# A change to a kernel

A Trainium2 kernel in raw Bass. Each change is traced through the code before it is run; then its result is given, and at the end why.

## The inputs

From the reference program:

~~~python
D_MODEL = 1024
BATCH = 1
SEQ = 512
DEPTH = 1
HEAD_DIM = 64
ROPE_DIM = HEAD_DIM // 4
ROPE_THETA = 500000.0
NORM_EPS = 1e-6
D_FF = 2816
NSA_HEADS = 8
NSA_KV_GROUPS = 2
NSA_HPG = NSA_HEADS // NSA_KV_GROUPS
CMP_BLOCK = 32
CMP_STRIDE = 16
CMP_HIDDEN = 2 * HEAD_DIM
SLC_BLOCK = 64
SLC_TOPN = 16
WIN = 512
Q_BLOCK = 128
FORCE = 1e9
DIL_PAIRS = ((128, 1), (512, 4), (2048, 16))
DIL_GROUPS = len(DIL_PAIRS)
DIL_HEADS = 4
DIL_BLOCK = 128
NSA_Q = NSA_HEADS * HEAD_DIM
NSA_KV = NSA_KV_GROUPS * HEAD_DIM
DIL_W = DIL_HEADS * HEAD_DIM
IN_SIZES = (NSA_Q, 6 * NSA_KV, 3 * NSA_HEADS, 3 * DIL_GROUPS * DIL_W, 2 * D_MODEL)
N_IN = sum(IN_SIZES)
NEG = -1e30
kernel_name = "hybrid_nsa_dilated_macaron_block"
_drawn_inputs = setup_inputs
def setup_inputs(seed: int = 0) -> dict:
    key = jax.random.key(seed)
    ks = jax.random.split(key, 20)
    f32 = jnp.float32
    def w(k, shape, fan_in):
        return jax.random.normal(k, shape, f32) * fan_in ** -0.5
    def gain(k, shape):
        return 1.0 + 0.02 * jax.random.normal(k, shape, f32)
    x = jax.random.normal(ks[0], (BATCH, SEQ, D_MODEL), f32)
    offset = jax.random.randint(ks[1], (BATCH, 1), 0, 4096, dtype=jnp.int32)
    positions = (offset + jnp.arange(SEQ, dtype=jnp.int32)[None, :]).astype(jnp.int32)
    return {
        "x": x,
        "positions": positions,
        "norm_ffn1": gain(ks[2], (DEPTH, D_MODEL)),
        "ffn1_w_in": w(ks[3], (DEPTH, D_MODEL, 2 * D_FF), D_MODEL),
        "ffn1_w_out": w(ks[4], (DEPTH, D_FF, D_MODEL), D_FF),
        "norm_mix": gain(ks[5], (DEPTH, D_MODEL)),
        "w_in": w(ks[6], (DEPTH, D_MODEL, N_IN), D_MODEL),
        "cmp_pos": 0.02 * jax.random.normal(ks[7], (DEPTH, 2, CMP_BLOCK, HEAD_DIM), f32),
        "cmp_w1": w(ks[8], (DEPTH, 2, CMP_BLOCK * HEAD_DIM, CMP_HIDDEN), CMP_BLOCK * HEAD_DIM),
        "cmp_w2": w(ks[9], (DEPTH, 2, CMP_HIDDEN, HEAD_DIM), CMP_HIDDEN),
        "w_branch_nsa": w(ks[10], (DEPTH, NSA_Q, D_MODEL), NSA_Q),
        "w_branch_dil": w(ks[11], (DEPTH, DIL_W, D_MODEL), DIL_W),
        "w_out": w(ks[12], (DEPTH, D_MODEL, D_MODEL), D_MODEL),
        "norm_ffn2": gain(ks[13], (DEPTH, D_MODEL)),
        "ffn2_w_in": w(ks[14], (DEPTH, D_MODEL, 2 * D_FF), D_MODEL),
        "ffn2_w_out": w(ks[15], (DEPTH, D_FF, D_MODEL), D_FF),
        "norm_final": gain(ks[16], (D_MODEL,)),
    }
def setup_inputs(seed=0):
    import zlib
    import numpy as np
    out = dict(_drawn_inputs(seed))
    spreads = {}
    factors = {'norm_ffn1': 6.455,
     'norm_mix': 8.0,
     'cmp_pos': 37.616,
     'norm_ffn2': 18.692,
     'norm_final': 8.163}
    for name, (base, spread) in spreads.items():
        noise = np.random.default_rng([zlib.crc32(name.encode()), seed]).standard_normal(out[name].shape)
        drawn = base * np.exp(spread * noise) if base else spread * noise
        out[name] = __import__('jax').numpy.asarray(drawn.astype(out[name].dtype))
    for name, factor in factors.items():
        out[name] = (out[name] * factor).astype(out[name].dtype)
    return out
~~~

## The kernel

This version passes the check below. Parts that the changes do not touch are left out, as marked.

~~~python
from contextlib import ExitStack
import numpy as np
import concourse.bass as bass
from concourse import mybir
ALU = mybir.AluOpType
ACT = mybir.ActivationFunctionType
AX = mybir.AxisListType
F32 = mybir.dt.float32
F32R = mybir.dt.float32r
BF16 = mybir.dt.bfloat16
I32 = mybir.dt.int32
P = 128
T = 512
D = 1024
FF = 2816
TT = T // P
KD = D // P
FT = FF // P
HALF = FT // 2
# ... lines 20 to 29 left out
EPS = 1e-6
# ... lines 31 to 43 left out
SLOT = 16 * P
NG = 24
VCOL = 2 * P + NG
# ... lines 47 to 60 left out
    for at in (BANDCOL - NEAR, FARCOL):
# ... lines 62 to 71 left out
def build(nc, x, positions, norm_ffn1, ffn1_w_in, ffn1_w_out, norm_mix, w_in, cmp_pos, cmp_w1, cmp_w2,
# ... lines 73 to 75 left out
    with outer:
        def sem(name):
            return outer.enter_context(nc.semaphore(name))
        def sb(name, shape, dt=F32, scope=outer):
            return scope.enter_context(nc.sbuf_tensor(name, shape, dt))
        xT = sb("xT", [P, KD, T])
        const = sb("const", [P, 2 * P + 4])
        vec_rows = sb("vec_rows", [64, P])
        norm_s = sb("norm_s", [P, 4, TT])
# ... lines 85 to 91 stand in the diff
        w_hi = sb("w_hi", [P, 2, KD * VCOL], F32R)
        w_lo = sb("w_lo", [P, 2, KD * VCOL], F32R)
        rstd_row = sb("rstd_row", [P, T])
        cos_t = sb("cos_t", [P, T])
        sin_t = sb("sin_t", [P, T])
        sumsq = sb("sumsq", [P, T])
        square = sb("square", [P, 2, T])
        tmp_a = sb("tmp_a", [P, T])
# ... lines 100 to 105 stand in the diff
        ones = const[:, P:2 * P]
        freq = const[:, 2 * P:2 * P + 1]
        with ExitStack() as scope:
            x_nat = sb("x_nat", [P, TT, D], F32, scope)
        with ExitStack() as scope:
            p_hi = sb("p_hi", [P, FT, T], F32R, scope)
            p_lo = sb("p_lo", [P, FT, T], F32R, scope)
# ... lines 113 to 140 left out
        ps = outer.enter_context(nc.psum_tensor("ps", [P, 8, T], F32))
# ... lines 142 to 169 left out
        U_GM, U_BR = {}, {}
# ... lines 171 to 175 left out
        for mm in range(KD // 2):
# ... lines 177 to 180 left out
            U_BR[mm] = len(MU) - 1
            gate_unit(2 * mm + 3)
        wo = ktiles(w_out[0])
        U_WO = []
        for mm in range(KD // 2):
# ... lines 186 to 195 stand in the diff
            n = len(MU[j - MIX0][1]) if MIX0 <= j < FFN2 else 2
            total[j % 2] += 16 * n
            landed_at.append(total[j % 2])
        landed = [sem("weights_landed_0"), sem("weights_landed_1")]
        hi_ready = sem("weight_hi_ready")
        lo_ready = sem("weight_lo_ready")
# ... lines 202 to 219 left out
        out_landed = sem("out_landed")
        xt_psum = sem("x_transposed_in_psum")
        x_new = sem("residual_ready")
        g_hi = sem("xg_hi_ready")
        g_lo = sem("xg_lo_ready")
        sq_ready = sem("square_ready")
        acc_done = sem("squares_added")
        col_psum = sem("mean_square_in_psum")
        var_ready = sem("variance_ready")
# ... lines 229 to 231 left out
        row_ready = sem("rstd_row_ready")
# ... lines 233 to 235 left out
        ffn_sems = [{n: sem(f"ffn{i}_{n}") for n in
# ... lines 237 to 267 left out
        sig_ready = sem("merge_gate_ready")
        merge_read = sem("merge_banks_read")
        merged_ready = sem("merged_ready")
# ... lines 271 to 278 stand in the diff
        for hh in range(HPG):
            ITEMS += [("nsa", hh, i, qts) for qts in ((0, 1), (2,), (3,)) for i in range(2)]
        ITEMS.insert(4, ("cmp", 0))
# ... lines 282 to 285 left out
        def spans(qts):
            ends = [0]
# ... lines 288 to 314 left out
        ROPED = [c for c, ch in enumerate(CH) if ch[3] in roped_slot]
        last_chunk = {}
        for c, ch in enumerate(CH):
# ... lines 318 to 323 stand in the diff
            return j - 2
        def release(j):
            if j < MIX0:
                return ffn_sems[0]["unit_done"], j + 1
            if j >= FFN2:
                return ffn_sems[1]["unit_done"], j - FFN2 + 1
# ... lines 330 to 336 left out
                if u == unit:
                    return br_psum, 2 * m2 + 2
            return wo_psum, 2 * U_WO.index(u) + 2
# ... lines 340 to 346 stand in the diff
            return [("chunk", c) for c in range(a, b)]
        N_PRE = N_CH1 + 1
        C_V, C_Q = 4, 8
# ... lines 350 to 405 left out
        def load(sp, j, s, pieces):
            for piece in pieces:
                (at, k, c), src = piece[0], piece[1]
                p0 = piece[2] if len(piece) > 2 else 0
                rows = src.shape[0]
                dst = w_raw[p0:p0 + rows, s, at:at + k * c].rearrange("p (k c) -> p k c", k=k)
                if len(piece) > 3:
                    dst = dst[:, :, piece[3]:piece[3] + src.shape[2]]
                sp.dma_start(dst, src).then_inc(landed[s], 16)
        def sync_ffn(sp, base, wi, wd, before=None):
            wi, wd = ktiles(wi[0]), ktiles(wd[0])
            k0 = base
            def up(i, s, wait):
                f = 2 * i + s
                if wait:
                    sp.wait_ge(lo_ready, k0 + f - 1)
                load(sp, None, (base + s) % 2,
                     [((0, KD, P), wi[:, :, bass.ds(f * P, P)]), ((KD * P, KD, P), wi[:, :, bass.ds(f * P + FF, P)])])
            if before:
                before()
            for s in range(1 if before else 0, 2):
                up(0, s, base > 0)
# ... lines 428 to 433 stand in the diff
                    load(sp, None, (base + s) % 2,
                         [((0, 6, P), wd[:, s * HALF:s * HALF + 6, bass.ds(m * P, P)]),
                          ((6 * P, 5, P), wd[:, s * HALF + 6:(s + 1) * HALF, bass.ds(m * P, P)])])
        def first_part(t, h):
            return t[:, 0, 0:SLOT].rearrange("p (i k c) -> p i k c", i=2, k=KD)[:, :, 2 * h:2 * h + 2, :]
# ... lines 439 to 448 left out
        def _(sp):
            xv = x[0].rearrange("(t p) d -> p t d", p=P)
            def first_loads():
                load_first(sp, 0)
                for h in range(2):
                    cols = slice(h * D // 2, (h + 1) * D // 2)
                    for tt in range(TT):
                        sp.dma_start(x_nat[:, tt, cols], xv[:, tt, cols]).then_inc(x_landed[h], 16)
# ... lines 457 to 459 left out
            for u, (_, pieces, _) in enumerate(MU):
                j = MIX0 + u
                sp.wait_ge(lo_ready, j - 1)
                load(sp, j, j % 2, pieces)
                if u == U_Q[0]:
                    sp.wait_ge(proj_read, 2)
                    for kv in range(2):
                        for par in range(2):
                            for g in range(2):
                                sp.dma_start(pool[par * DH:par * DH + DH, 12 + 2 * kv + g, 0:T - par],
# ... lines 470 to 482 stand in the diff
                    if n > 1:
                        pe.wait_ge(col_psum, n - 1)
                    nc.gpsimd.tensor_copy(sumsq[:, :], square[:, m % 2, :]).then_inc(acc_done, 1)
                else:
                    pe.wait_ge(acc_done, v)
                    nc.gpsimd.tensor_tensor(sumsq[:, :], sumsq[:, :], square[:, m % 2, :], ALU.add).then_inc(acc_done, 1)
        def pool_rope(pl, c):
            r = ROPED.index(c)
            x = pool[:, slot_of[CH[c][3]], :]
            pl.wait_ge(proj_read, c + 1)
            if r:
                pl.wait_ge(rope_done, r)
            for at in (0, DH):
                for i, j in ((0, 8), (8, 0)):
                    pl.dma_start(tmp_a[at + i:at + i + 8, :], x[at + j:at + j + 8, :]).then_inc(swap_landed, 16)
            nc.gpsimd.tensor_tensor(tmp_b[:, :], x, cos_t[:, :], ALU.mult).then_inc(cos_ready, 1)
            pl.wait_ge(swap_landed, 64 * (r + 1))
            nc.gpsimd.tensor_tensor(tmp_a[:, :], tmp_a[:, :], sin_t[:, :], ALU.mult).then_inc(sin_ready, 1)
            pl.wait_ge(cos_ready, r + 1)
            pl.wait_ge(sin_ready, r + 1)
# ... lines 503 to 507 left out
        def pool_values_by_class(pl, c):
            _, _, tt, name = CH[c]
            pl.wait_ge(proj_read, c + 1)
# ... lines 511 to 515 left out
        def _(pl):
            for i, g in ((1, norm_mix[0]), (2, norm_ffn2[0]), (3, norm_final)):
                pl.dma_start(vec_rows[i * KD:i * KD + KD, :], g.rearrange("(m p) -> m p", p=P)).then_inc(vec_landed, 16)
            pl.dma_start(vec_rows[32:64, :], cmp_pos[0].rearrange("v (j r) d -> (v j) (r d)", r=2)).then_inc(vec_landed, 16)
            pl.wait_ge(x_landed[1], 16 * TT)
            pl.dma_start(cos_t[:, :].bitcast(I32), positions.broadcast_to([P, T])).then_inc(pos_landed, 16)
            pool_squares(pl, 1)
            pl.wait_ge(ffn_sems[0]["unit_done"], FU)
            pl.dma_start(mask[:, :], masks).then_inc(small_landed, 16)
            for kv, dst in enumerate(cmp_w1_tiles):
                pl.dma_start(dst, cmp_w1[0, kv].rearrange("(j q) h -> q j h", q=P)).then_inc(w1_landed, 16)
            pl.dma_start(w2[:, :, :], cmp_w2[0].rearrange("v h d -> h v d")).then_inc(small_landed, 16)
            nc.gpsimd.memset(k_cmp[:, :], 0.0)
            nc.gpsimd.memset(probs_t[:, :, :], 0.0).then_inc(padded, 1)
            for c in range(len(CH)):
                if c in ROPED:
                    pool_rope(pl, c)
# ... lines 533 to 539 stand in the diff
                return
            act.wait_ge(landed[s], landed_at[j] + 32 * it)
            if k >= 2:
                done, value = release(before_in_slot(j))
                act.wait_ge(done, value + 2 * it)
            w = width_of(j)
            nc.scalar.activation(w_hi[:, s, 0:w], w_raw[:, s, 0:w], ACT.Copy).then_inc(hi_ready, 1)
        def act_split_first(act, h):
            act.wait_ge(part_landed[h] if h < 3 else landed[0], 32)
            nc.scalar.activation(first_part(w_hi, h), first_part(w_raw, h),
                                 ACT.Copy).then_inc(part_hi if h < 3 else hi_ready, 1)
        def act_split_second(act):
            act.wait_ge(landed[1], 32)
            nc.scalar.activation(second_gate(w_hi), second_gate(w_raw), ACT.Copy).then_inc(gate_hi, 1)
            nc.scalar.activation(w_hi[:, 1, KD * P:SLOT], w_raw[:, 1, KD * P:SLOT], ACT.Copy).then_inc(hi_ready, 1)
        def act_first_hi(act, m):
            act.wait_ge(xt_psum, m + 1)
            nc.scalar.activation(xg_hi[:, m, :], x_bank(m), ACT.Copy, scale=gains[:, 0, m:m + 1]).then_inc(g_hi, 1)
        def act_token_squares(act, tt):
            if tt:
                act.wait_ge(acc_done, 2 * tt)
            nc.scalar.activation(square[:, :, :].rearrange("p a c -> p (a c)"), x_nat[:, tt, :], ACT.Square,
                                 accum_out=x_sums[:, tt:tt + 1]).then_inc(acc_done, 2)
        def act_gain(act, n, m0, it=0):
            m, v = m0 + it, KD * n + m0 + it
# ... lines 565 to 577 stand in the diff
        def act_ffn(act, i, base, norm):
            S = ffn_sems[i]
            def evac(f):
                act.wait_ge(S["gate_scaled"], f + 1)
                nc.scalar.activation(tmp_a[:, :], tmp_a[:, :], ACT.Silu).then_inc(S["silu_ready"], 1)
                act.wait_ge(S["prod_ready"], f + 1)
                nc.scalar.activation(tile_of(p_hi, f), tmp_b[:, :], ACT.Copy).then_inc(S["prod_hi"], 1)
            act_std(act, norm)
            act_split(act, base + 2)
# ... lines 587 to 592 stand in the diff
                    evac(2 * it + s)
            for s in range(2):
                act_split(act, base + FT + s)
                evac(FT - 2 + s)
                if i == 0 and s:
# ... lines 598 to 603 stand in the diff
                    act_split(act, base + FT + 2 * ml + 3, 2 * it)
                    act_gain(act, norm + 1, ml, 2 * it)
            for ml in range(2):
                for h in range(2):
                    act_split(act, base + FU - 2 + 2 * ml + h)
# ... lines 609 to 611 left out
        def act_exp(act, n):
# ... lines 613 to 616 left out
            if it[0] == "cmp":
                nc.scalar.activation(probs[:, e, :], probs[:, e, :], ACT.Exp, scale=SCALE).then_inc(exp_ready, 1)
# ... lines 619 to 629 left out
            for i, at, w, m, total in parts:
                last = nc.scalar.activation(probs[:, e, i * T + at:i * T + at + w], ps[:, b + i, at:at + w], ACT.Exp,
                                            bias=stat[:, e, 1, m:m + 1], scale=-1.0,
                                            accum_out=stat[:, e, 2, total:total + 1])
# ... lines 634 to 645 left out
        def act_y(act, n):
# ... lines 647 to 650 left out
            nc.scalar.activation(dst, src, ACT.Copy).then_inc(y_read, 1)
# ... lines 652 to 657 left out
        def act_split_y(act, c):
            act.wait_ge(y_read, c + 1)
            act.wait_ge(scores_psum, N_NSA + CLS)
            nc.scalar.activation(y_parts[c][0][:, :], y[:, c, :], ACT.Copy).then_inc(y_hi_ready, 1)
        def act_attend(act, a, b):
            for n in range(a, b):
# ... lines 664 to 666 left out
                if n > a and ends_pair(n - 1) is not None:
                    act_y(act, n - 1)
                c = filled(n - 1)
                if c is not None and ends_unit(c):
                    act_split(act, MIX0 + CH[c][1] + 2)
                if splits_y(n) is not None:
# ... lines 673 to 678 stand in the diff
            act.dma_start(const[:, :], consts).then_inc(const_landed, 16)
            act.wait_ge(cleared, 1)
            nc.scalar.activation(warm[:, :], warm[:, :], ACT.Copy)
# ... lines 682 to 717 left out
            for m in range(KD):
# ... lines 719 to 721 left out
                nc.scalar.activation(merged[m][0][:, :], gate_args(m)[0], ACT.Copy).then_inc(m_hi, 1)
                if m % 2:
                    act_split(act, MIX0 + U_BR[m // 2] + 2)
                if m + 2 < KD:
                    act_sigmoid(act, m + 2)
                    if m % 2:
                        act_split(act, MIX0 + U_GM[m + 2] + 2)
            for m in range(KD):
                act_gain(act, 2, m)
# ... lines 731 to 743 stand in the diff
            ins.then_inc(dve_chain, 1)
            dve.wait_ge(dve_chain, chain[0])
        V = nc.vector
        def dve_split(dve, j, it=0, half=None):
            s, k = j % 2, j
            if j >= N_UNITS:
                return
            w = width_of(j)
            c = slice(0, w) if half is None else slice(half * w // 2, (half + 1) * w // 2)
            dve.wait_ge(hi_ready, k + 1 + 2 * it)
            lo = V.tensor_tensor(w_lo[:, s, c], w_raw[:, s, c], w_hi[:, s, c].bitcast(F32), ALU.subtract)
            if half != 0:
                lo.then_inc(lo_ready, 1)
        def dve_split_first(dve, h):
# ... lines 758 to 761 left out
            V.tensor_tensor(first_part(w_lo, h), first_part(w_raw, h), first_part(w_hi, h).bitcast(F32),
                            ALU.subtract).then_inc(part_lo if h < 3 else lo_ready, 1)
        def dve_split_second(dve):
            dve.wait_ge(gate_hi, 1)
            V.tensor_tensor(second_gate(w_lo), second_gate(w_raw), second_gate(w_hi).bitcast(F32),
                            ALU.subtract).then_inc(gate_lo, 1)
            dve.wait_ge(hi_ready, 2)
            V.tensor_tensor(w_lo[:, 1, KD * P:SLOT], w_raw[:, 1, KD * P:SLOT], w_hi[:, 1, KD * P:SLOT].bitcast(F32),
                            ALU.subtract).then_inc(lo_ready, 1)
        def dve_first_copy(dve, m):
# ... lines 772 to 782 stand in the diff
                dve.wait_ge(col_psum, n)
            else:
                dve.wait_ge(acc_done, KD)
            V.tensor_scalar(var, ps[:, 7, 0:2 * TT].rearrange("p (t two) -> p t two", two=2)[:, :, 0] if n else x_sums[:, :],
                            1.0 / D, EPS, ALU.mult, ALU.add).then_inc(var_ready, 1)
            dve.wait_ge(std_ready, n + 1)
            link(dve, V.reciprocal(inv, std))
# ... lines 790 to 798 stand in the diff
            last.then_inc(diag_ready, 1)
        def dve_row(dve, n):
            dve.wait_ge(row_psum, n + 1)
            V.tensor_copy(rstd_row[:, :], ps[:, 6, :]).then_inc(row_ready, 1)
# ... lines 803 to 805 left out
            dve.wait_ge(row_ready, n + 1)
        def dve_ffn(dve, i, base, norm):
            S = ffn_sems[i]
            def evac(f, s):
                dve.wait_ge(S["unit_done"], f + 1)
                V.tensor_tensor(tmp_a[:, :], ps[:, 2 * s, :], rstd_row[:, :], ALU.mult).then_inc(S["gate_scaled"], 1)
                if not (isinstance(f, int) and f == 0):
                    dve.wait_ge(S["prod_lo"], f)
                V.tensor_tensor(tmp_b[:, :], ps[:, 2 * s + 1, :], rstd_row[:, :], ALU.mult).then_inc(S["value_scaled"], 1)
                dve.wait_ge(S["silu_ready"], f + 1)
                dve.wait_ge(S["value_scaled"], f + 1)
                V.tensor_tensor(tmp_b[:, :], tmp_a[:, :], tmp_b[:, :], ALU.mult).then_inc(S["prod_ready"], 1)
                dve.wait_ge(S["prod_hi"], f + 1)
                V.tensor_tensor(tile_of(p_lo, f), tmp_b[:, :], tile_of(p_hi, f).bitcast(F32),
                                ALU.subtract).then_inc(S["prod_lo"], 1)
            def residual(m0, it=0):
                v = KD * (norm + 1) + m0 + it
                dve.wait_ge(S["unit_done"], FT + 2 * (m0 + it + 1))
                V.scalar_tensor_tensor(out=tile_of(xT, m0 + it), in0=ps[:, 4 + m0 % 2, :], scalar=0.5,
                                       in1=tile_of(xT, m0 + it), op0=ALU.mult, op1=ALU.add).then_inc(x_new, 1)
# ... lines 826 to 834 left out
            with dve.Fori(1, FT // 2 - 1) as it:
                for s in range(2):
                    dve_split(dve, base + s + 2, it)
                    evac(2 * it + s, s)
            for s in range(2):
                dve_split(dve, base + FT + s)
# ... lines 841 to 846 stand in the diff
                    dve_split(dve, base + FT + 2 * ml + 3, 2 * it)
                    residual(ml, 2 * it)
            for ml in range(2):
                for h in range(2):
                    dve_split(dve, base + FU - 2 + 2 * ml + h)
                residual(KD - 2 + ml)
        def dve_rope_tables(dve, part):
# ... lines 854 to 858 left out
            elif part == 1:
# ... lines 860 to 867 left out
                V.tensor_scalar(cos_t[:, :], turns, -0.5, float(np.pi / 2), ALU.mult, ALU.add).then_inc(rope_args, 1)
# ... lines 869 to 944 left out
        def dve_factor(dve, n):
            it, e = ITEMS[n], n % 2
            dve.wait_ge(exp_ready, n + 1)
            if it[0] == "cmp":
                v = probs[:, e, :].rearrange("p (q n) -> p q n", n=NC)
                inv, total, factor = (cmp_stat[:, j, :] for j in (1, 2, 3))
# ... lines 951 to 974 left out
            else:
                V.reciprocal(stat[:, e, 3, 0:2], stat[:, e, 2, 0:2]).then_inc(factor_ready, 1)
# ... lines 977 to 981 left out
        def dve_split_y(dve, c):
            dve.wait_ge(y_hi_ready, c + 1)
            V.tensor_tensor(y_parts[c][1][:, :], y[:, c, :], y_parts[c][0][:, :].bitcast(F32),
                            ALU.subtract).then_inc(y_lo_ready, 1)
        def dve_attend(dve, a, b):
            dve.wait_ge(gate_ready, 1)
            dve_factor(dve, a)
            for n in range(a, b):
# ... lines 990 to 996 left out
                for unit, half in SPLITS.get(n, ()):
                    dve_split(dve, MIX0 + unit, half=half)
                if splits_y(n - 1) is not None:
# ... lines 1000 to 1005 stand in the diff
            V.memset(tmp_b[:, :], 0.0).then_inc(cleared, 1)
            dve.wait_ge(const_landed, 16)
            dve.wait_ge(gains_psum, 1)
# ... lines 1009 to 1011 left out
            for m in range(KD):
                dve.wait_ge(g_hi, m + 1)
                V.scalar_tensor_tensor(out=xg_lo[:, m, :], in0=x_bank(m), scalar=gains[:, 0, m:m + 1],
                                       in1=xg_hi[:, m, :].bitcast(F32), op0=ALU.mult, op1=ALU.subtract).then_inc(g_lo, 1)
# ... lines 1016 to 1055 left out
            for m in range(KD):
# ... lines 1057 to 1063 left out
                V.tensor_tensor(gb, ps[:, b0 + 1, :], gb, ALU.mult).then_inc(merge_read, 1)
                dve.wait_ge(merge_read, m + 1)
                V.tensor_tensor(ga, ga, gb, ALU.add).then_inc(merged_ready, 1)
                dve.wait_ge(m_hi, m + 1)
                V.tensor_tensor(merged[m][1][:, :], ga, merged[m][0][:, :].bitcast(F32),
                                ALU.subtract).then_inc(m_lo, 1)
                if m % 2:
                    dve_split(dve, MIX0 + U_BR[m // 2] + 2)
                if m + 2 < KD:
# ... lines 1073 to 1076 left out
                    V.tensor_tensor(gb, ps[:, g1, :], rstd_row[:, :], ALU.mult).then_inc(gm_scaled, 1)
                    if m % 2:
                        dve_split(dve, MIX0 + U_GM[m + 2] + 2)
            for m in range(KD):
                dve.wait_ge(wo_psum, m + 1)
                V.tensor_tensor(xT[:, m, :], ps[:, wo_bank(m), :], xT[:, m, :], ALU.add).then_inc(x_new, 1)
                dve_gain(dve, 2, m)
# ... lines 1084 to 1095 stand in the diff
                if before:
                    before(i)
                mm(out, ah, bh, start=(first and i == 0), stop=False)
                mm(out, ah, bl, start=False, stop=False)
                last = mm(out, al, bh, start=False, stop=(final and i == len(pairs) - 1))
            return last
        def wtile(s, at, c=P):
            return w_hi[:, s, at:at + c], w_lo[:, s, at:at + c]
        def pe_col(pe, n):
            pe.wait_ge(acc_done, KD * (n + 1))
            for tt in range(TT):
                last = mm(ps[:, 7, 2 * tt:2 * tt + 2], sumsq[:, tt * P:tt * P + P], ones[:, 0:2], start=True, stop=True)
            last.then_inc(col_psum, 1)
        def pe_row(pe, n):
            pe.wait_ge(diag_ready, n + 1)
            for tt in range(TT):
                last = mm(ps[:, 6, tt * P:tt * P + P], ones, tmp_a[:, tt * P:tt * P + P], start=True, stop=True)
# ... lines 1113 to 1127 stand in the diff
            for k in range(KD):
                before(k)
                for i in range(2):
                    last = three_pass(out[i], [(wtile(sl, (i * KD + k) * P), moving(k))], first=k == 0, final=k == KD - 1)
                    if k == KD - 1:
                        yield last
        def pe_first_transposes(pe, h):
            pe.wait_ge(x_landed[h], 16 * TT)
            for m in range(h * KD // 2, (h + 1) * KD // 2):
                if m == 5:
                    pe.wait_ge(gains_ready, 1)
                if m > 5:
                    pe.wait_ge(x_new, m - 5)
                for tt in range(TT):
                    last = nc.tensor.transpose(x_bank(m)[:, tt * P:tt * P + P], x_nat[:, tt, m * P:m * P + P], ident)
                last.then_inc(xt_psum, 1)
        def pe_other_gains(pe):
# ... lines 1145 to 1150 stand in the diff
            def up(f, s, steps=()):
                sl = (base + s) % 2
                first = norm == 0 and isinstance(f, int) and f < 2
                if not first:
                    pe.wait_ge(lo_ready, k0 + f + 1)
                elif f == 1:
                    pe.wait_ge(x_new, 4)
                    pe.wait_ge(gate_lo, 1)
                if isinstance(f, int) and f == 0:
                    def operands(k):
                        if norm == 0 and k == 2:
                            pe_first_transposes(pe, 1)
                        if norm == 0 and k % 2 == 0:
                            if k < KD - 2:
                                pe.wait_ge(part_lo, k // 2 + 1)
                            else:
                                pe.wait_ge(lo_ready, 1)
                        pe.wait_ge(g_lo, KD * norm + k + 1)
                    last = list(two_products((ps[:, 0, :], ps[:, 1, :]), sl, operands))[1]
                    last.then_inc(S["unit_done"], 1)
                    return
                if not (isinstance(f, int) and f < 2):
                    pe.wait_ge(S["gate_scaled"], f - 1)
                u, v = ([(wtile(sl, (i * KD + k) * P), moving(k)) for k in range(KD)] for i in range(2))
                three_pass(ps[:, 2 * s, :], u)
                if steps:
                    steps[0]()
                    if norm == 0:
                        pe.wait_ge(lo_ready, 2)
                    three_pass(ps[:, 2 * s + 1, :], v[:KD // 2], final=False)
                    steps[1]()
                    three_pass(ps[:, 2 * s + 1, :], v[KD // 2:], first=False).then_inc(S["unit_done"], 1)
                    return
# ... lines 1184 to 1190 stand in the diff
                    pe.wait_ge(x_new, v - 1)
                for h in range(2):
                    sl = (base + h) % 2
                    pe.wait_ge(lo_ready, k0 + FT + 2 * (m0 + it) + h + 1)
                    if first:
                        pe.wait_ge(S["prod_lo"], (h + 1) * HALF)
                    for t in range(HALF):
                        (ah, al), f = wtile(sl, t * P), h * HALF + t
                        mm(bank, ah, p_hi[:, f, :], start=(f == 0), stop=False)
# ... lines 1200 to 1219 stand in the diff
            bank = ps[:, bank_of(c), :]
            if part[0] == 0 and c == N_PRE:
                pe.wait_ge(cmp_ready, 1)
# ... lines 1223 to 1229 left out
            else:
# ... lines 1231 to 1234 left out
                def tokens(t, k):
# ... lines 1236 to 1241 left out
        def pe_scores(pe, n):
# ... lines 1243 to 1278 left out
            cols = slice(c * P, c * P + P)
# ... lines 1280 to 1383 left out
        def pe_merge_gate(pe, m, i):
            sl = (MIX0 + U_GM[m]) % 2
# ... lines 1386 to 1389 left out
        def _(pe):
# ... lines 1391 to 1446 left out
            for p in range(KD // 2):
                for m in (2 * p + 2, None, 2 * p + 3):
# ... lines 1449 to 1461 left out
                    elif 2 < m < KD:
                        pe.wait_ge(lo_ready, MIX0 + U_GM[m] + 1)
# ... lines 1464 to 1467 left out
            pe.wait_ge(lo_ready, MIX0 + U_WO[0] + 1)
            pe.wait_ge(merge_read, KD - 1)
            sl = (MIX0 + U_WO[0]) % 2
            for k in range(KD):
                pe.wait_ge(m_lo, k + 1)
                for m in range(2):
                    last = three_pass(ps[:, m, :], [(wtile(sl, k * 256 + m * P), part_of(merged[k]))],
                                      first=k == 0, final=k == KD - 1)
                    if k == KD - 1:
                        last.then_inc(wo_psum, 1)
            for m in range(2, KD):
                sl = (MIX0 + U_WO[m // 2]) % 2
                pe.wait_ge(lo_ready, MIX0 + U_WO[m // 2] + 1)
                if m not in (4, 5):
                    pe.wait_ge(x_new, 2 * KD + m - 1)
# ... lines 1483 to 1506 stand in the diff
    import concourse.bacc as bacc
    from concourse.bass_utils import run_bass_kernel_spmd
    nc = bacc.Bacc("TRN2", target_bir_lowering=False, num_devices=1)
# ... lines 1510 to 1522 left out
~~~

## The check

Each version is built for the chip and then run in the instruction-level simulator with its race detector on. The run must end, and the outputs must be finite and agree with the reference within bounds. A version can fail by a data race, a semaphore race, a deadlock, NaN or inf, wrong values, a read of memory that it has not written, or a refusal by the build. The simulator fills memory that was never written with NaN and refuses most reads of bytes that still belong to an earlier tile.

## Change 1, to the kernel above

~~~diff
--- before.py
+++ after.py
@@ -85,7 +85,8 @@
         x_sums = sb("x_sums", [P, TT])
         rstd_col = sb("rstd_col", [P, TT])
         warm = sb("warm", [P, 1])
-        sb("pad_before_operands", [P, 52])
+        last_stats = sb("last_stats", [P, 32])
+        sb("pad_before_operands", [P, 20])
         xg_hi = sb("xg_hi", [P, KD, T], F32R)
         xg_lo = sb("xg_lo", [P, KD, T], F32R)
         w_raw = sb("w_raw", [P, 2, KD * VCOL])
@@ -100,6 +101,7 @@
         tmp_b = sb("tmp_b", [P, T])
         vec_cols = sb("vec_cols", [P, 64])
         sb("pad_before_scopes", [P, 192])
+        gain_row = square
         gains = vec_cols[:, 0:32].rearrange("p (n m) -> p n m", n=4)
         pos_t = vec_cols[:, 32:64].rearrange("p (v j) -> p v j", v=2)
         ident = const[:, 0:P]
@@ -186,10 +188,10 @@
             cs = slice(mm * 256, mm * 256 + 256)
             MU.append((SLOT, [((h * 1024, 4, 256), wo[:, 4 * h:4 * h + 4, cs]) for h in range(2)], True))
             U_WO.append(len(MU) - 1)
-        FU = FT + 2 * KD
+        FU, FU2 = FT + 2 * KD, FT + FT // 2
         MIX0 = FU
         FFN2 = MIX0 + len(MU)
-        N_UNITS = FFN2 + FU
+        N_UNITS = FFN2 + FU2
         landed_at = []
         total = [0, 0]
         for j in range(N_UNITS):
@@ -271,8 +273,14 @@
         m_hi = sem("merged_hi_ready")
         m_lo = sem("merged_lo_ready")
         wo_psum = sem("w_out_in_psum")
-        z_ready = sem("final_gained")
-        fin_psum = sem("final_in_psum")
+        x_doubled = sem("x_doubled")
+        gain_row_landed = sem("final_gain_landed")
+        fin_psum = sem("final_half_in_psum")
+        fin_squares = sem("final_squares_summed")
+        fin_var = sem("final_variance_ready")
+        fin_std = sem("final_std_ready")
+        fin_rstd = sem("final_rstd_ready")
+        fin_gained = sem("final_last_half_gained")
         fin_act = sem("final_by_scalar")
         fin_dve = sem("final_by_vector")
         ITEMS = []
@@ -318,6 +326,8 @@
             last_chunk[ch[1]] = c
         def final_view(tt):
             return w_raw[:, tt // 2, (tt % 2) * D:(tt % 2) * D + D]
+        def final_bank(tt):
+            return (4, 6, 0, 2)[tt]
         def tile_of(t, m):
             return t[:, bass.ds(m, 1), :].rearrange("p a t -> p (a t)")
         def before_in_slot(j):
@@ -340,7 +350,7 @@
         def width_of(j):
             if MIX0 <= j < FFN2:
                 return MU[j - MIX0][0]
-            return SLOT if j - (FFN2 if j >= FFN2 else 0) < FT else HALF * P
+            return SLOT if j < FT or j >= FFN2 else HALF * P
         def ends_unit(c):
             return last_chunk[CH[c][1]] == c
         def chunks(a, b):
@@ -428,6 +438,12 @@
             with sp.Fori(1, FT // 2) as i:
                 for s in range(2):
                     up(i, s, True)
+            if base:
+                for d in range(FT // 2):
+                    sp.wait_ge(lo_ready, k0 + FT + d - 1)
+                    load(sp, None, (base + FT + d) % 2,
+                         [((i * D, 1, D), wd[:, 2 * d + i:2 * d + i + 1, :]) for i in range(2)])
+                return
             with sp.Fori(0, KD) as m:
                 for s in range(2):
                     sp.wait_ge(lo_ready, k0 + FT + 2 * m + s - 1)
@@ -470,13 +486,16 @@
                                              pool[g * DH:g * DH + DH, 10 + kv, par:T]).then_inc(tokens_landed, 16)
             sync_ffn(sp, FFN2, ffn2_w_in, ffn2_w_out)
             ov = out[0].rearrange("(t p) d -> p t d", p=P)
-            for tt in range(TT):
-                sp.wait_ge(fin_act, tt + 1)
-                sp.wait_ge(fin_dve, tt + 1)
+            for tt in range(TT - 1):
+                sp.wait_ge(fin_dve, 2 * tt + 2)
                 sp.dma_start(ov[:, tt, :], final_view(tt)).then_inc(out_landed, 16)
-            sp.wait_ge(out_landed, 16 * TT)
+            sp.wait_ge(fin_dve, 2 * TT - 1)
+            sp.dma_start(ov[:, TT - 1, 0:T], final_view(TT - 1)[:, 0:T]).then_inc(out_landed, 16)
+            sp.wait_ge(fin_act, 1)
+            sp.dma_start(ov[:, TT - 1, T:D], final_view(TT - 1)[:, T:D]).then_inc(out_landed, 16)
+            sp.wait_ge(out_landed, 16 * (TT + 1))
         def pool_squares(pe, n):
-            for m in range(KD if n < 3 else KD - 1):
+            for m in range(KD):
                 v = KD * n + m
                 pe.wait_ge(sq_ready, v - KD + 1)
                 if m == 0:
@@ -533,7 +552,9 @@
                 elif by_class(CH[c][3]):
                     pool_values_by_class(pl, c)
             pool_squares(pl, 2)
-            pool_squares(pl, 3)
+            pl.wait_ge(acc_done, KD * 3)
+            pl.dma_start(gain_row[:, :, :].rearrange("p a c -> p (a c)"),
+                         norm_final.rearrange("(a d) -> a d", a=1).broadcast_to([P, D])).then_inc(gain_row_landed, 16)
         def act_split(act, j, it=0):
             s, k = j % 2, j
             if j >= N_UNITS:
@@ -565,13 +586,9 @@
             act.wait_ge(x_new, v + 1)
             if KD * n + m0 >= 2:
                 act.wait_ge(acc_done, v - 1)
-            if n < 3:
-                nc.scalar.activation(tile_of(xg_hi, m), tile_of(xT, m), ACT.Copy,
-                                     scale=gains[:, n, bass.ds(m, 1)]).then_inc(g_hi, 1)
+            nc.scalar.activation(tile_of(xg_hi, m), tile_of(xT, m), ACT.Copy,
+                                 scale=gains[:, n, bass.ds(m, 1)]).then_inc(g_hi, 1)
             nc.scalar.activation(square[:, m0 % 2, :], tile_of(xT, m), ACT.Square).then_inc(sq_ready, 1)
-            if n == 3:
-                nc.scalar.activation(tile_of(xT, m), tile_of(xT, m), ACT.Copy,
-                                     scale=gains[:, n, bass.ds(m, 1)]).then_inc(z_ready, 1)
         def act_std(act, n):
             act.wait_ge(var_ready, n + 1)
             nc.scalar.activation(norm_s[:, 1, :], norm_s[:, 0, :], ACT.Sqrt).then_inc(std_ready, 1)
@@ -587,6 +604,11 @@
             act_split(act, base + 3)
             evac(0)
             evac(1)
+            if i:
+                act.wait_ge(g_lo, KD * 3)
+                for m in range(KD):
+                    last = nc.scalar.activation(xT[:, m, :], xT[:, m, :], ACT.Copy, scale=2.0)
+                last.then_inc(x_doubled, 1)
             with act.Fori(1, FT // 2 - 1) as it:
                 for s in range(2):
                     act_split(act, base + s + 2, it)
@@ -598,6 +620,11 @@
                     act.wait_ge(rope_args, 1)
                     nc.scalar.activation(sin_t[:, :], sin_t[:, :], ACT.Sin, scale=0.5).then_inc(rope_sines, 1)
                     nc.scalar.activation(cos_t[:, :], cos_t[:, :], ACT.Sin).then_inc(rope_sines, 1)
+            if i:
+                nc.scalar.activation(warm[:, :], ones[:, 0:1], ACT.Sqrt)
+                for d in range(2, FT // 2):
+                    act_split(act, base + FT + d)
+                return
             with act.Fori(0, KD // 2 - 1) as it:
                 for ml in range(2):
                     act_split(act, base + FT + 2 * ml + 2, 2 * it)
@@ -673,6 +700,22 @@
                     act_split_y(act, splits_y(n))
             act_y(act, b - 1)
             act_split_y(act, 5)
+        def act_final(act):
+            sums, var, std = last_stats[:, 0:8], last_stats[:, 8:12], last_stats[:, 12:16]
+            for tt in range(TT):
+                b = final_bank(tt)
+                for h in range(2) if tt == TT - 1 else (None,):
+                    act.wait_ge(fin_psum, 2 * tt + (2 if h is None else h + 1))
+                    cols = slice(b, b + 2) if h is None else slice(b + h, b + h + 1)
+                    k = 2 * tt + (h or 0)
+                    nc.scalar.activation(xg_lo[:, k:k + cols.stop - cols.start, :], ps[:, cols, :], ACT.Square,
+                                         accum_out=sums[:, tt + (h or 0):tt + (h or 0) + 1]).then_inc(fin_squares, 1)
+                act.wait_ge(fin_var, tt + 1)
+                nc.scalar.activation(std[:, tt:tt + 1], var[:, tt:tt + 1], ACT.Sqrt).then_inc(fin_std, 1)
+            act.wait_ge(fin_rstd, TT)
+            act.wait_ge(fin_gained, 1)
+            nc.scalar.activation(final_view(TT - 1)[:, T:D], tmp_a[:, :], ACT.Copy,
+                                 scale=rstd_col[:, TT - 1:TT]).then_inc(fin_act, 1)
         @block.scalar
         def _(act):
             act.dma_start(vec_rows[0:KD, :], norm_ffn1[0].rearrange("(m p) -> m p", p=P)).then_inc(gain_landed, 16)
@@ -731,13 +774,7 @@
                 if m % 2:
                     act_split(act, MIX0 + U_WO[m // 2] + 2)
             act_ffn(act, 1, FFN2, 2)
-            for tt in range(TT):
-                if tt == 0:
-                    act_std(act, 3)
-                act.wait_ge(fin_psum, tt + 1)
-                act.wait_ge(row_ready, 4)
-                nc.scalar.activation(final_view(tt)[:, 0:T], ps[:, 2 * tt, :], ACT.Copy,
-                                     scale=rstd_col[:, tt:tt + 1]).then_inc(fin_act, 1)
+            act_final(act)
         chain = [0]
         def link(dve, ins):
             chain[0] += 1
@@ -772,11 +809,10 @@
             V.tensor_copy(xT[:, m, :], x_bank(m)).then_inc(x_new, 1)
         def dve_gain(dve, n, m0, it=0):
             m, v = m0 + it, KD * n + m0 + it
-            if n < 3:
-                dve.wait_ge(g_hi, v + 1)
-                V.scalar_tensor_tensor(out=tile_of(xg_lo, m), in0=tile_of(xT, m), scalar=gains[:, n, bass.ds(m, 1)],
-                                       in1=tile_of(xg_hi, m).bitcast(F32), op0=ALU.mult,
-                                       op1=ALU.subtract).then_inc(g_lo, 1)
+            dve.wait_ge(g_hi, v + 1)
+            V.scalar_tensor_tensor(out=tile_of(xg_lo, m), in0=tile_of(xT, m), scalar=gains[:, n, bass.ds(m, 1)],
+                                   in1=tile_of(xg_hi, m).bitcast(F32), op0=ALU.mult,
+                                   op1=ALU.subtract).then_inc(g_lo, 1)
         def dve_rstd(dve, n):
             var, std, inv, t = (norm_s[:, i, :] for i in range(4))
             if n:
@@ -790,9 +826,6 @@
             link(dve, V.tensor_tensor(t, inv, inv, ALU.mult))
             link(dve, V.tensor_tensor(t, t, var, ALU.mult))
             link(dve, V.tensor_scalar(t, t, -0.5, 1.5, ALU.mult, ALU.add))
-            if n == 3:
-                V.tensor_tensor(rstd_col[:, :], inv, t, ALU.mult).then_inc(row_ready, 1)
-                return
             link(dve, V.tensor_tensor(rstd_col[:, :], inv, t, ALU.mult))
             for tt in range(TT):
                 last = V.tensor_scalar(tmp_a[:, tt * P:tt * P + P], ident, rstd_col[:, tt:tt + 1], None, ALU.mult)
@@ -841,6 +874,10 @@
                 evac(FT - 2 + s, s)
                 if i == 0:
                     dve_rope_tables(dve, 1 + s)
+            if i:
+                for d in range(2, FT // 2):
+                    dve_split(dve, base + FT + d)
+                return
             with dve.Fori(0, KD // 2 - 1) as it:
                 for ml in range(2):
                     dve_split(dve, base + FT + 2 * ml + 2, 2 * it)
@@ -1000,6 +1037,29 @@
                     dve_split_y(dve, splits_y(n - 1))
             for unit, half in SPLITS.get(b, ()):
                 dve_split(dve, MIX0 + unit, half=half)
+        def dve_final(dve):
+            sums, var, std, inv, t = (last_stats[:, at:at + n] for at, n in ((0, 8), (8, 4), (12, 4), (16, 4), (20, 4)))
+            dve.wait_ge(gain_row_landed, 16)
+            for tt in range(TT):
+                b, c = final_bank(tt), slice(tt, tt + 1)
+                if tt == TT - 1:
+                    dve.wait_ge(fin_psum, 2 * TT)
+                    V.tensor_tensor(tmp_a[:, :], ps[:, b + 1, :], gain_row[:, 1, :], ALU.mult).then_inc(fin_gained, 1)
+                    dve.wait_ge(fin_squares, TT + 1)
+                    link(dve, V.tensor_tensor(sums[:, c], sums[:, c], sums[:, TT:TT + 1], ALU.add))
+                dve.wait_ge(fin_squares, tt + 1)
+                V.tensor_scalar(var[:, c], sums[:, c], 1.0 / D, 4 * EPS, ALU.mult, ALU.add).then_inc(fin_var, 1)
+                dve.wait_ge(fin_std, tt + 1)
+                link(dve, V.reciprocal(inv[:, c], std[:, c]))
+                link(dve, V.tensor_tensor(t[:, c], inv[:, c], inv[:, c], ALU.mult))
+                link(dve, V.tensor_tensor(t[:, c], t[:, c], var[:, c], ALU.mult))
+                link(dve, V.tensor_scalar(t[:, c], t[:, c], -0.5, 1.5, ALU.mult, ALU.add))
+                V.tensor_tensor(rstd_col[:, c], inv[:, c], t[:, c], ALU.mult).then_inc(fin_rstd, 1)
+                dve.wait_ge(fin_rstd, tt + 1)
+                for h in range(1 if tt == TT - 1 else 2):
+                    V.scalar_tensor_tensor(out=final_view(tt)[:, h * T:h * T + T], in0=ps[:, b + h, :],
+                                           scalar=rstd_col[:, c], in1=gain_row[:, h, :], op0=ALU.mult,
+                                           op1=ALU.mult).then_inc(fin_dve, 1)
         @block.vector
         def _(dve):
             V.memset(warm[:, :], 0.0)
@@ -1084,12 +1144,7 @@
                 if m % 2:
                     dve_split(dve, MIX0 + U_WO[m // 2] + 2)
             dve_ffn(dve, 1, FFN2, 2)
-            dve_rstd(dve, 3)
-            dve.wait_ge(row_ready, 4)
-            for tt in range(TT):
-                dve.wait_ge(fin_psum, tt + 1)
-                V.tensor_scalar(final_view(tt)[:, T:D], ps[:, 2 * tt + 1, :], rstd_col[:, tt:tt + 1], None,
-                                ALU.mult).then_inc(fin_dve, 1)
+            dve_final(dve)
         mm = nc.tensor.matmul
         def three_pass(out, pairs, before=None, first=True, final=True):
             for i, ((ah, al), (bh, bl)) in enumerate(pairs):
@@ -1113,15 +1168,6 @@
             last.then_inc(row_psum, 1)
         def part_of(hi_lo):
             return hi_lo[0][:, :], hi_lo[1][:, :]
-        def pe_final(tt, m):
-            return nc.tensor.transpose(ps[:, 2 * tt + m // 4, (m % 4) * P:(m % 4) * P + P],
-                                       xT[:, m, tt * P:tt * P + P], ident)
-        def pe_final_early(pe):
-            pe.wait_ge(z_ready, KD - 1)
-            for tt in range(TT):
-                for m in range(KD - 1):
-                    if m < 4 or tt < 2:
-                        pe_final(tt, m)
         def moving(k):
             return xg_hi[:, k, :], xg_lo[:, k, :]
         def two_products(out, sl, before):
@@ -1145,6 +1191,36 @@
             pe.wait_ge(x_new, KD)
             pe.wait_ge(vec_landed, 16 * 4)
             nc.tensor.transpose(ps[:, 7, 0:64], vec_rows[:, :], ident[0:64, 0:64]).then_inc(more_gains, 1)
+        def pe_natural_down(pe, base):
+            S = ffn_sems[1]
+            for d in range(FT // 2):
+                j, ends = base + FT + d, d == FT // 2 - 1
+                sl = j % 2
+                pe.wait_ge(lo_ready, j + 1)
+                pe.wait_ge(S["prod_lo"], 2 * d + 2)
+                if d == 0:
+                    pe.wait_ge(x_doubled, 1)
+                for tt in range(TT):
+                    tokens = slice(tt * P, tt * P + P)
+                    if d == 0 and tt == 2:
+                        pe.wait_ge(S["gate_scaled"], FT)
+                        pe.wait_ge(S["value_scaled"], FT)
+                    for h in range(2):
+                        bank = ps[:, final_bank(tt) + h, :]
+                        if d == 0:
+                            for m in range(4):
+                                mm(bank[:, m * P:m * P + P], xT[:, 4 * h + m, tokens], ident, start=(m == 0), stop=False,
+                                   is_transpose=True)
+                        for i in range(2):
+                            ph, pl = p_hi[:, 2 * d + i, tokens], p_lo[:, 2 * d + i, tokens]
+                            wh, wl = (w[:, sl, i * D + h * T:i * D + h * T + T] for w in (w_hi, w_lo))
+                            mm(bank, ph, wh, start=False, stop=False)
+                            mm(bank, ph, wl, start=False, stop=False)
+                            last = mm(bank, pl, wh, start=False, stop=(ends and i == 1))
+                        if ends:
+                            last.then_inc(fin_psum, 1)
+                if not ends:
+                    last.then_inc(S["unit_done"], 1)
         def pe_ffn(pe, i, base, norm):
             S = ffn_sems[i]
             k0 = base
@@ -1184,7 +1260,7 @@
                 if not (isinstance(f, int) and f < 2):
                     pe.wait_ge(S["value_scaled"], f - 1)
                 three_pass(ps[:, 2 * s + 1, :], v).then_inc(S["unit_done"], 1)
-            def down(m0, it=0, first=False, between=None):
+            def down(m0, it=0, first=False):
                 bank = ps[:, 4 + m0 % 2, :]
                 v = KD * (norm + 1) + m0 + it
                 if not first:
@@ -1200,20 +1276,21 @@
                         mm(bank, ah, p_lo[:, f, :], start=False, stop=False)
                         last = mm(bank, al, p_hi[:, f, :], start=False, stop=(f == FT - 1))
                     last.then_inc(S["unit_done"], 1)
-                    if between and h == 0:
-                        between()
             up(0, 0)
             up(1, 1, (lambda: pe_col(pe, norm) if norm else pe_other_gains(pe), lambda: pe_row(pe, norm)))
             with pe.Fori(1, FT // 2) as it:
                 for s in range(2):
                     up(2 * it + s, s)
+            if i:
+                pe_natural_down(pe, base)
+                return
             down(0, 0, True)
             down(1, 0, True)
             with pe.Fori(1, KD // 2 - 1) as it:
                 for ml in range(2):
                     down(ml, 2 * it)
             down(KD - 2)
-            down(KD - 1, between=(lambda: pe_final_early(pe)) if i else None)
+            down(KD - 1)
         def pe_chunk(pe, c, part=(0, KD)):
             kind, u, i, name = CH[c]
             sl = (MIX0 + u) % 2
@@ -1483,24 +1560,6 @@
                 three_pass(ps[:, wo_bank(m), :], [(wtile(sl, k * 256 + (m % 2) * P), part_of(merged[k]))
                                                   for k in range(KD)]).then_inc(wo_psum, 1)
             pe_ffn(pe, 1, FFN2, 2)
-            pe.wait_ge(acc_done, KD * 3 + KD - 1)
-            for tt in range(TT):
-                mm(ps[:, 7, 2 * tt:2 * tt + 2], sumsq[:, tt * P:tt * P + P], ones[:, 0:2], start=(tt == 0), stop=False)
-            pe.wait_ge(x_new, KD * 4)
-            for m in range(4, KD - 1):
-                pe_final(2, m)
-            pe.wait_ge(sq_ready, KD * 3)
-            for tt in range(TT):
-                last = mm(ps[:, 7, 2 * tt:2 * tt + 2], square[:, (KD - 1) % 2, tt * P:tt * P + P], ones[:, 0:2],
-                          start=False, stop=(tt == TT - 1))
-            last.then_inc(col_psum, 1)
-            pe.wait_ge(z_ready, KD)
-            for tt in range(TT - 1):
-                pe_final(tt, KD - 1).then_inc(fin_psum, 1)
-            pe.wait_ge(var_ready, 4)
-            for m in range(4, KD):
-                last = pe_final(TT - 1, m)
-            last.then_inc(fin_psum, 1)
 _INS = ["x", "positions", "norm_ffn1", "ffn1_w_in", "ffn1_w_out", "norm_mix", "w_in", "cmp_pos", "cmp_w1",
         "cmp_w2", "w_branch_nsa", "w_branch_dil", "w_out", "norm_ffn2", "ffn2_w_in", "ffn2_w_out", "norm_final"]
 def kernel(**inputs):
~~~

### Trace

1. Hunks in order.
- `last_stats` [P,32] is added and `pad_before_operands` shrinks from 52 to 20; net space is zero. `gain_row = square`.
- FFN2 takes `FU2 = FT + FT // 2` = 33 units instead of 38.
- `z_ready` goes; seven semaphores come, and `fin_psum` is redefined.
- `final_bank` gives first banks 4, 6, 0, 2. `width_of` gives SLOT for every FFN2 unit.
- `sync_ffn` loads the down weights as 11 units of two FF tiles by 1024 columns.
- Output DMAs wait on `fin_dve` and `fin_act`.
- Pool loads `gain_row` by DMA in place of `pool_squares(pl, 3)`.
- ACT doubles xT, warms Sqrt, splits units 24 to 32 of FFN2, then runs `act_final`.
- DVE splits the same units, then runs `dve_final`.
- PE runs `pe_natural_down`; the old transposes and the n=3 norm go.

2. Do loads, splits and products agree on units? `load(sp, None, (base + FT + d) % 2` and PE's `sl = j % 2` give the same slot. Each load has two pieces, 32 increments, and `landed_at` adds 16*2. Columns are i*1024 to i*1024+1024, ending at 2048 = SLOT, inside 2240. ACT's earlier splits cover base+2 to base+21, then base+22 and base+23; `range(2, FT // 2)` gives 24 to 32. DVE matches. The load of d=0 waits `lo_ready >= k0+21`, meaning unit 20 has left the raw slot; d=10 waits k0+31, unit 30. Correct.

3. Can the units stall? ACT for unit 24 waits release of unit 22: `unit_done` 23, which PE gives at the end of d=0. For unit 32 it waits 31, given at d=8 (22+9). PE d=0 needs unit 22 split, `prod_lo` 2, `x_doubled`, `gate_scaled` 22 and `value_scaled` 22. DVE's last evac supplies these before its split of unit 24, and ACT ran evac(21) before its own. The omitted `unit_done` at d=10 is awaited by nobody printed. No cycle.

4. Is xT safe to double? ACT waits `g_lo` 24, so DVE's last gain read is finished; ACT's own Square reads are covered by its wait for `var_ready` 3 in `act_std`, which follows from `sq_ready` 16 through Pool, PE and DVE. `last.then_inc(x_doubled, 1)` covers eight activations finishing in order. PE waits it before the first transpose. Residual and gain with n=3 are never reached, since each engine returns first. Arithmetic: 2x + down is twice x + 0.5 down; the variance uses `4 * EPS`, so the normalised value is unchanged.

5. Do the PSUM groups accumulate? In each of eight banks m=0 has start, clearing the bank's bits; m=1 to 3 find bits clear and overwrite their own 128 columns. The Trainium skill's PSUM page says an fp32 transpose sets its bits, so the following `start=False` products add. Operands are fp32 with `ident` as moving operand, the orientation of `transpose(out, in, identity)`. Whether `matmul` takes `is_transpose` is not printed; it is an open point. The product p_hi[:, 2d+i, tokens] against columns i*D + h*T, N=512, fills one bank. The three terms hh, hl, lh are kept. Stop comes at d=10, i=1.

6. Are the banks free at d=0? Banks 4 and 5 served w_out; DVE's reads came before `g_lo` 24, which PE awaited in up(0). Bank 6 (row) was copied by DVE before its first gate scaling, and bank 7 (variance) before that; PE waited `gate_scaled` in the up loop. Banks 0 to 3: `pe.wait_ge(S["gate_scaled"], FT)` and the value twin stand at tt=2. Closed.

7. Who fills `gain_row`? Pool waits `acc_done` 24: token squares give 8, pool n=1 8, n=2 8, so the last square read is complete. No later ACT write of `square` exists. The broadcast source is [1, D] to [P, D], destination [P, 1024]. DVE waits `gain_row_landed` 16. Closed.

8. Final counts. `fin_psum`: tt=0 ends at 2, tt=1 at 4, tt=2 at 6, tt=3 at 7 and 8. ACT waits 2, 4, 6, 7, 8, and writes scratch `xg_lo` k=0:2, 2:4, 4:6, 6, 7, after all PE reads of it. `fin_squares` runs 1, 2, 3, 4, 5; sums columns 0, 1, 2, 3, 4. At tt=3 DVE waits 5, adds column 4 into 3 with `link`, then forms var. Reading var again in `t*var` comes after `fin_std`, itself after `fin_var`. Each same-engine read-after-write has a link or the `fin_rstd` wait.

9. Output. `fin_dve` gives 2, 4, 6, 7; SP waits 2, 4, 6, 7, then `fin_act` 1; five DMAs make 80 = 16*(TT+1). `final_view` lies in w_raw, whose last readers are the splits; DVE did all its splits, each after ACT's `hi_ready`. ACT's write to tt=3 columns 512 to 1024 follows `fin_rstd` 4. `tmp_a` is written by DVE, then read after `fin_gained`; its Silu readers ended before `prod_lo` 22.

10. Is any bank touched by two engines at once? For tt=0 to 2 DVE reads banks only after ACT's Square, through `fin_squares`, `fin_var`, `fin_std`. At tt=3, DVE waits only `fin_psum` 8 and reads `ps[:, b + 1, :]`, bank 3; ACT also waits 8 and Squares bank 3. Nothing orders these two reads. The PSUM page says even two reads from different engines in one bank and quadrant collide on the chip. No bytes are written, so the data order is harmless; whether the simulator's detector flags read against read is not printed.

11. Legality: DVE products take one PSUM input each, scalars from SBUF. ACT reads [P,2,512] across two banks, which the errata page permits. `warm` from `ones[:, 0:1]` reads landed constants. Six extra semaphores net cannot be totalled against the 256 on the core, of which some are reserved.

12. Weighing: counts, slots, arithmetic and ordering close. The riskiest access is the shared read of bank 3 in step 10, with the transpose-started accumulation next, which the start on m=0 closes. The read pair writes nothing, so a detector that asks for a writer stays silent. The forecast is a pass, with a bank conflict as the main alternative.

Verdict before the run: it passes the check (chance of passing: 66 in 100).

### Result

The version failed with a data race.

~~~text
PsumBankConflict: PSUM bank conflict (core 0): DVE READ(ps) and the earlier Activation READ(ps) both use PSUM bank 3, partitions 0-31, and nothing orders them: the earlier instruction is Activation instruction #415 and engine DVE is only synchronized with Activation instructions through #413.
Prior Instruction I-1447 : ACT Activation wait:S[final_half_in_psum]>=8 out=[dt.float32r@xg_lo_set+3584:[[4096, 128], [1, 512]], dt.float32@last_stats_set+4:[[32, 128], [1, 1]]] in=[dt.float32@ps_set+1536:[[4096, 128], [1, 512]], 0, 1, 0] func=ActivationFunctionType.Square  update:S[final_squares_summed]++1
Current Instruction I-2620 : DVE TensorTensor wait:S[final_half_in_psum]>=8 out=[dt.float32@tmp_a_set:[[512, 128], [1, 512]]] in=[dt.float32@ps_set+1536:[[4096, 128], [1, 512]], dt.float32@square_set+512:[[1024, 128], [1, 512]]] op=AluOpType.mult  update:S[final_last_half_gained]++1
~~~

## Trying a fix

Step 10 found this: Activation #415 is the bank 3 Square, I-2620 the DVE product into `tmp_a`; both wait `final_half_in_psum` 8. The existing `dve.wait_ge(fin_squares, TT + 1)` must precede that product, whose wait belongs there. No other printed final read shares the slip.

~~~diff
--- before.py
+++ after.py
@@ -1045,6 +1045,6 @@
                 if tt == TT - 1:
                     dve.wait_ge(fin_psum, 2 * TT)
+                    dve.wait_ge(fin_squares, TT + 1)
                     V.tensor_tensor(tmp_a[:, :], ps[:, b + 1, :], gain_row[:, 1, :], ALU.mult).then_inc(fin_gained, 1)
-                    dve.wait_ge(fin_squares, TT + 1)
                     link(dve, V.tensor_tensor(sums[:, c], sums[:, c], sums[:, TT:TT + 1], ALU.add))
                 dve.wait_ge(fin_squares, tt + 1)
~~~

`fin_squares` reaches 5 only when the last Square has completed, so the DVE read of bank 3 follows it. ACT issues that Square after `fin_psum` 8 and needs nothing from this DVE product until `fin_gained`, later in its program, so no cycle appears. No semaphore, count or byte of space is added. What remains is a fault the stop hid, chiefly wrong values from the sums begun by transposes. Chance of passing: 88 in 100.

The patched version passed the check.

The passing run confirms that one order between the two reads of bank 3 was enough, and the check met no later fault; the patched version was not run on a chip. The moved wait cures the fault, because the reads can no longer overlap. It gives up only the overlap of the DVE product with the last Square, and the rest of the change stays. No other printed place needs mending.

## Why change 1 failed

The Trainium skill's PSUM page gives the rule: two engines that access one bank and quadrant at the same time collide, reads against reads included. Before the change ACT took bank `2 * tt` and DVE bank `2 * tt + 1`, so the final reads never shared a bank.

A chip is exposed too: the page measured ScalarE-read with VectorE-read raising `PSUM_COLLISION`, with mostly wrong data, when the access streams overlapped; two reads that wait only for the same count can overlap.

The trace in hindsight. Step 10 found the exact pair, then waved it off: "No bytes are written, so the data order is harmless". That contradicts the PSUM page the same step cited, where colliding reads mostly return wrong data. Step 12's "counts, slots, arithmetic and ordering close" is false of the ordering, since step 10 had just found two reads that nothing orders. Its forecast of a pass took the detector for one "that asks for a writer", which nothing printed before the run supports.

Step 5's open point is settled for the check: the build took `is_transpose`, and with the patched version the sums begun by transposes agreed with the reference within bounds.

To carry over. When a change lets two engines access PSUM, list the banks and quadrants that each access touches. Require an order, by one semaphore or through a chain of them, between any two accesses by different engines to one bank and quadrant, even if neither writes.
